# A change to a kernel

A Trainium2 kernel in raw Bass. Each change is traced through the code before it is run; then its result is given, and at the end why.

## The inputs

From the reference program:

~~~python
D_MODEL = 1024
BATCH = 1
SEQ = 512
DEPTH = 2
EPS = 1e-6
HEAD_DIM = 64
BRANCH_W = 512
N_BRANCH = 4
HG_HEADS = 8
HG_DK = 64
HG_DV = 64
HG_CHUNK = 64
MLA_HEADS = 8
MLA_Q_RANK = 256
MLA_KV_RANK = 128
MLA_NOPE = 64
MLA_ROPE = 32
MLA_V = 64
ROPE_BASE = 10000.0
MAX_POS_OFFSET = 4096
DIFF_HEADS = 4
DIFF_QK = 64
DIFF_V = 128
SWA_Q_HEADS = 8
SWA_KV_HEADS = 2
SWA_WINDOW = 128
Q_BLOCK = 128
N_EXPERTS = 16
N_GROUPS = 4
TOP_K = 2
D_FF_EXPERT = 256
IN_SPLITS = (
    HG_HEADS * HG_DK, HG_HEADS * HG_DK, HG_HEADS * HG_DV, HG_HEADS * HG_DV,
    MLA_Q_RANK, MLA_KV_RANK, MLA_ROPE,
    DIFF_HEADS * 2 * DIFF_QK, DIFF_HEADS * 2 * DIFF_QK, DIFF_HEADS * DIFF_V,
    SWA_Q_HEADS * HEAD_DIM, SWA_KV_HEADS * HEAD_DIM, SWA_KV_HEADS * HEAD_DIM,
    N_BRANCH * D_MODEL,
)
N_IN = sum(IN_SPLITS)
SPLIT_POINTS = tuple(sum(IN_SPLITS[:i + 1]) for i in range(len(IN_SPLITS) - 1))
kernel_name = 'hybrid_gated_hgrn2_mla_diff_swa_moe'
~~~

The reference program's inputs, by name, type and shape:

~~~text
x: float32 [1, 512, 1024]
c: float32 [1, 1024]
positions: int32 [1, 512]
ada_w: float32 [2, 1024, 6144]
ada_b: float32 [2, 6144]
norm_mix: float32 [2, 1024]
norm_ffn: float32 [2, 1024]
w_in: float32 [2, 1024, 8864]
hg_lb_logits: float32 [2, 512]
hg_onorm: float32 [2, 64]
mla_q_norm: float32 [2, 256]
mla_kv_norm: float32 [2, 128]
mla_w_uq: float32 [2, 256, 768]
mla_w_ukv: float32 [2, 128, 1024]
mla_qk_norm: float32 [2, 2, 96]
diff_qk_norm: float32 [2, 2, 64]
diff_lam: float32 [2, 4, 64]
diff_onorm: float32 [2, 128]
swa_qk_norm: float32 [2, 2, 64]
swa_sinks: float32 [2, 8]
w_branch: float32 [2, 4, 512, 1024]
w_out: float32 [2, 1024, 1024]
router_w: float32 [1024, 16]
router_bias: float32 [16]
moe_w_gate: float32 [2, 16, 1024, 256]
moe_w_up: float32 [2, 16, 1024, 256]
moe_w_down: float32 [2, 16, 256, 1024]
~~~

## The kernel

This version passes the check below. Parts that the changes do not touch are left out, as marked.

~~~python
import math
from contextlib import ExitStack, contextmanager
import numpy as np
import concourse.bass as bass
from concourse import mybir
from concourse.alu_op_type import AluOpType as ALU
F32, F32R, I32 = mybir.dt.float32, mybir.dt.float32r, mybir.dt.int32
ACT = mybir.ActivationFunctionType
AX = mybir.AxisListType.X
P = 128
D, S, DEPTH = 1024, 512, 2
NT, NC = S // P, D // P
# ... lines 13 to 22 left out
RING = 4
# ... lines 24 to 49 left out
NCOLP = 6 * NC + 2 * NC
PRIMED = "emptied handed slot_used sq_used qk_used attn_used tile_used added params_used qs_ready split_used x_ready".split()
class Program:
    def __init__(self, eng, name, rate):
        self.eng, self.name, self.rate = eng, name, rate
        self.count, self.frames = {}, []
    def value(self, kind, sem, less=0):
# ... lines 57 to 59 left out
        for loop, i, before in self.frames:
# ... lines 61 to 69 left out
    def mark(self, sem, n=1):
        key = "seen", sem.name
        self.count[key] = self.count.get(key, 0) + n
    def next(self, sem, n=1):
        self.mark(sem, n)
        return self.value("seen", sem)
    def so_far(self, sem):
        return self.value("seen", sem)
    def gives(self, sem, n=1):
        key = "sent", sem.name
        self.count[key] = self.count.get(key, 0) + n
        return n
    def given(self, sem, less=0):
        return self.value("sent", sem, less)
# ... lines 84 to 177 left out
def param_count(l):
    return 48 + 16 * len(ROWS) + (32 if l == 0 else 0)
# ... lines 180 to 183 left out
def build(nc, a, out, rate):
    with ExitStack() as ctx:
# ... lines 186 to 193 left out
        X = sb("X", NC, S)
        H = sb("H", NC, S)
        M16 = sb("M16", 4096)
        Y = sb("Y", NB, NT, S)
# ... lines 198 to 201 left out
        SQKV = sb("SQKV", NT, 768)
        SC = sb("SC", 6, S)
        ident = sb("ident", P)
        ones = sb("ones", P)
# ... lines 206 to 210 left out
        pcols = sb("pcols", P)
        colT = sb("colT", NCOLP)
        mod = sb("mod", 6 * NC)
# ... lines 214 to 251 left out
        weigh = sb("weigh", 2, NT)
# ... lines 253 to 260 left out
        ps = ctx.enter_context(nc.psum_tensor("ps", [P, 8, 512], F32))
        def signal(name):
            return ctx.enter_context(nc.semaphore(name))
        def signals(name, n=2):
            return [signal(f"{name}{i}") for i in range(n)]
        filled, emptied, handed = (signals(n, 8) for n in ("filled", "emptied", "handed"))
        slot_loaded, slot_used = (signals(n, RING) for n in ("slot_loaded", "slot_used"))
        (sq_ready, sq_used, d_ready, e_ready, qs_ready, ks_ready, qk_used, attn_used, tile_used,
         added, split_used, high_ready, split_ready) = (signals(n) for n in (
             "sq_ready", "sq_used", "d_ready", "e_ready", "qs_ready", "ks_ready", "qk_used",
             "attn_used", "tile_used", "added", "split_used", "high_ready", "split_ready"))
        place_loaded, over_loaded = signals("place_loaded", SLOTS), signals("over_loaded", AHEAD)
# ... lines 273 to 281 stand in the diff
        (inputs_loaded, seteven_loaded, params_loaded, out_stored) = (signal(n) for n in (
            "inputs_loaded", "seteven_loaded", "params_loaded", "out_stored"))
        gates_stored, gates_loaded = signals("gates_stored"), signals("gates_loaded")
        vector_step, scalar_step, pool_step = (
            signal(n) for n in ("vector_step", "scalar_step", "pool_step"))
        (constants_ready, setup_ready, tables_ready, gates_done, gates_copied, gates_ready,
         gates_used, stage_done, x_spilled, x_back, even_loaded, odd_loaded,
         params_used, lamsum_ready, lamexp_ready, h_ready, decay_step, log_ready,
# ... lines 290 to 296 stand in the diff
             "params_used", "lamsum_ready", "lamexp_ready", "h_ready",
             "decay_step", "log_ready", "k_ready",
# ... lines 299 to 305 stand in the diff
        x_dram = nc.dram_tensor("x_cols", (P, NC * S), F32).ap()
        y_dram = nc.dram_tensor("y_rows", (2 * S, D), F32).ap()
        block = ctx.enter_context(nc.Block())
# ... lines 309 to 311 left out
        def bank(b, n=512):
            return ps[:, b, 0:n]
        def bank3(b, k, n):
            return ps[:, b, 0:k * n].rearrange("p (k n) -> p k n", k=k)
        def tt(t):
            return slice(t * P, (t + 1) * P)
        def heads(ap, n):
            return ap.rearrange("p (h d) -> p h d", h=n)
        def flat(ap):
            return ap.rearrange("p a b -> p (a b)")
# ... lines 322 to 325 left out
        def half(ap, j, a):
# ... lines 327 to 341 left out
        sqkv = flat(SQKV[:, :, :])
# ... lines 343 to 348 left out
        sc = flat(SC[:, :, :])
# ... lines 350 to 390 left out
        where_both = sc[:, 2 * S:2 * S + 4 * NT * BLOCKS].rearrange("p (f n b) -> p f n b", f=2, b=BLOCKS)
        place_of, whole = heads(sc[:, 5 * S:5 * S + 2 * NT * NE], 2), heads(sc[:, 5 * S + 128:5 * S + 320], 3)
        over = sc[:, 5 * S + 320:5 * S + 320 + EXTRA * NE]
        iota_i = nc.alloc_sbuf_tensor_at("iota_i", [P, P], I32, offset=place["SC"])
        gated = [sc[:, i * S:i * S + FF] for i in range(2)]
        hidden = [sc[:, i * S + FF:(i + 1) * S] for i in range(2)]
        hidden_T = heads(sc[:, 4 * S:4 * S + FF], 2)
        y_rows = flat(CM[:, :, :])[:, 0:D], spare[:, 0:D]
        y_two = [heads(flat(Y[:, t]), 2) for t in range(NT)]
# ... lines 400 to 405 stand in the diff
            return SQKV[:, t, 0:512].rearrange("p (a g d) -> p g a d", a=4, g=2)[:, u]
        def norm_of(step, t):
            if step == "hg_norm":
                return hgO[:, t], SC[:, 0], HEADS, HD
            if step == "c_norm":
                w, at = ((QR, 0), (KVR, QR))[t]
                return CM[:, :, at:at + w], sc[:, 0:NT * w], NT, w
            if step == "up":
                return qk_tile[t % 2], sc[:, 0:1536], 2 * HEADS, QKD
# ... lines 415 to 420 left out
        def _(eng):
            p = Program(eng, "sp", rate)
            def alone():
                eng.sem_inc(waited, 1)
# ... lines 425 to 454 left out
            def rows_of_ada(l, section, i, to, sem):
                w = layer("ada_w", l).rearrange("(k p) n -> p k n", p=P)
                eng.dma_start(heads(to, 2), w[:, 2 * i:2 * i + 2, bass.ds(section * D, D)]).then_inc(sem, p.gives(sem, 16))
            def row_load(l, i):
                rows_of_ada(l, 1, i, late_ada[i], row_loaded[i])
            def params(l):
                eng.wait_ge(params_used, p.so_far(params_used))
# ... lines 462 to 482 left out
            for l in range(DEPTH):
# ... lines 484 to 493 left out
                def late(i):
                    for u in range(2):
                        w = layer("ada_w", l).rearrange("(k p) n -> p k n", p=P)
                        eng.dma_start(heads(late_ada[i % 2 * 2 + u], NC),
                                      w[:, :, bass.ds(4 * D + (2 * i + u) * 256, 256)]).then_inc(
                            (even_loaded, odd_loaded)[i % 2], p.gives((even_loaded, odd_loaded)[i % 2], 16))
                FIRST = dict(hf="hf", hq="hq", hi="hi", hg="hg", cq="cq", ckv="ckv", c="dq", d="sq", gate="gate")
                for key in RING_ORDER:
# ... lines 502 to 510 left out
                    if kind == "ada":
                        if i >= RING:
                            ada_load(l, key)
                    elif kind == "branch":
                        if i >= 4:
                            eng.wait_ge(gates_used, p.next(gates_used))
# ... lines 517 to 523 stand in the diff
                        if i == 3:
                            for n in range(2):
                                eng.wait_ge(gates_stored[n], p.given(gates_stored[n]))
                                alone()
# ... lines 528 to 567 left out
                for t in range(NT):
                    eng.wait_ge(h_copied, p.next(h_copied, 2))
                    alone()
                    eng.dma_start(hd[:, t], h_tok[t]).then_inc(h_stored, p.gives(h_stored, 16))
                for b, m in RELEASES:
                    p.mark(expert_used)
                    if b + AHEAD < BLOCKS and SEQ[b + AHEAD] < NE:
                        eng.wait_ge(expert_used, p.so_far(expert_used))
                        alone()
                        expert(b + AHEAD, m)
                if l + 1 < DEPTH:
                    done_at = p.so_far(expert_used) - len(RELEASES) + 1
                    for i in range(RING - 1):
                        eng.wait_ge(expert_used, done_at + last_use({j: at for at, j in slot_ring.items()}[
# ... lines 582 to 602 left out
        def _(eng):
# ... lines 604 to 606 left out
            def alone():
                eng.sem_inc(waited, 1)
            owed = []
            def later(sem):
                owed.append(sem)
            def free(b):
                eng.wait_ge(emptied[b], p.so_far(emptied[b]))
                eng.wait_ge(handed[b], p.so_far(handed[b]))
            def mm(o, lhsT, rhs, start=True, stop=True, last=False, transpose=False):
                if transpose:
                    ins = nc.tensor.transpose(o, lhsT, rhs)
                else:
                    ins = nc.tensor.matmul(o, lhsT, rhs, start=start, stop=stop)
                if owed and not last:
                    ins.then_inc(owed[0], p.gives(owed.pop(0)))
                return ins
            def turn(o, src, k=P, last=False):
                return mm(o, src, ident[0:k, 0:k], last=last, transpose=True)
# ... lines 625 to 627 left out
            def warm(n, b):
                free(b)
                for _ in range(n):
                    mm(bank(b, 2 * P), ident[:, :], flat(lmask[:, 0:2]))
# ... lines 632 to 645 left out
            def product(b, w, m, ready=None):
                for k in range(NC):
                    if ready is not None:
                        eng.wait_ge(act_ready, ready[k])
# ... lines 650 to 653 left out
            def tokens(key, n=256, banks=(0, 2, 1, 3), order=range(NT)):
# ... lines 655 to 662 left out
                for sem in used:
                    later(sem)
            def features(key, banks, ready=None):
# ... lines 666 to 677 left out
                for sem in used:
                    later(sem)
            def gates(kind, n, units):
# ... lines 681 to 686 left out
                for at in range(lo, hi):
# ... lines 688 to 695 left out
                    if k == NC - 1:
                        ins.then_inc(gates_done, p.gives(gates_done))
                        if c % 2:
                            for sem in used:
                                later(sem)
            eng.wait_ge(ident_ready, p.next(ident_ready))
            eng.wait_ge(inputs_loaded, p.next(inputs_loaded, 64))
            for c in range(NC):
                b = 2 + c % 2
                free(b)
                for t in range(NT):
                    last = t == NT - 1
                    ins = turn(ps[:, b, tt(t)], xin[:, t, tt(c)], last=last)
                    if last:
                        ins.then_inc(filled[b], p.gives(filled[b]))
# ... lines 711 to 716 stand in the diff
                eng.wait_ge(sq_ready[c % 2], p.next(sq_ready[c % 2]))
                ins = mm(bank(2), ones[:, :], SC[:, c % 2], c == 0, c == NC - 1, last=True)
                if c == NC - 1:
                    ins.then_inc(filled[2], p.gives(filled[2]))
                    p.mark(handed[2])
                    later(sq_used[c % 2])
                else:
                    ins.then_inc(sq_used[c % 2], p.gives(sq_used[c % 2]))
            def y_turn(src, br):
                for t in range(NT):
# ... lines 727 to 730 left out
                    else:
                        eng.wait_ge(emptied[t % 2], p.so_far(emptied[t % 2]))
# ... lines 733 to 893 left out
            def section(b, s=0):
                free(b)
                eng.wait_ge(summed, p.next(summed))
                for m in range(NC):
                    last = m == NC - 1
                    ins = mm(ps[:, b, m:m + 1], acc[s][:, tt(m)], ones[:, 0:1], last=last)
                    if last:
                        ins.then_inc(filled[b], p.gives(filled[b]))
                        p.mark(emptied[b])
            def mod_part(n, ks=range(2)):
                w = heads(late_ada[n], 2)
                if ks[0] == 0:
                    if n == 0:
                        free(7)
                        free(6)
                    eng.wait_ge(row_loaded[n], p.next(row_loaded[n], 16))
                for k in ks:
                    c = 2 * n + k
                    for half in range(2):
                        b, last = 7 - half, c == NC - 1
                        ins = mm(ps[0:1, b, :], cact[:, c:c + 1], w[:, k, half * 512:(half + 1) * 512], c == 0, last,
                                 last=last)
                        if last:
                            ins.then_inc(filled[b], p.gives(filled[b]))
                            p.mark(emptied[b])
            def row_section(b):
                free(b)
                for half in range(2):
                    eng.wait_ge(emptied[7 - half], p.so_far(emptied[7 - half]))
                    for m in range(4 * half, 4 * half + 4):
                        last = m == NC - 1
                        ins = mm(ps[:, b, m:m + 1], mod_row[:, tt(m)], ones[0:1, 0:1], last=last)
                        if last:
                            ins.then_inc(filled[b], p.gives(filled[b]))
                            p.mark(emptied[b])
            def do(step, i):
# ... lines 930 to 961 left out
                elif step == "swa_turn":
                    eng.wait_ge(gained, p.next(gained, 4))
                    for t in range(NT):
# ... lines 965 to 972 left out
                        turn(ps[:, 3, 0:P], SQKV[:, t, 512:640], last=True).then_inc(
# ... lines 974 to 986 left out
            mod_part(0)
            mod_part(1)
            free(2)
            eng.wait_ge(summed, p.next(summed))
            for t in range(NT):
                ins = mm(ps[:, 2, tt(t)], ones[:, :], diag[:, tt(t)], last=t == NT - 1)
            ins.then_inc(filled[2], p.gives(filled[2]))
            p.mark(handed[2])
# ... lines 995 to 1012 stand in the diff
                    features(("hf", u), (0, 1), ready if u == 0 else None)
                for u in range(2):
                    features(("hq", u), ((2, 3), (6, 7))[u])
# ... lines 1016 to 1021 left out
                warm(6, 5)
# ... lines 1023 to 1034 left out
                for b in (2, 3):
                    eng.wait_ge(emptied[b], p.so_far(emptied[b]))
# ... lines 1037 to 1053 left out
                for u in range(4):
# ... lines 1055 to 1062 left out
                    for sem in used:
                        later(sem)
# ... lines 1065 to 1129 left out
                def gate_up(j):
                    i = j % 2
                    eng.wait_ge(act_ready, p.next(act_ready, 6))
                    if j >= 2:
                        eng.wait_ge(hidden_ready[i], p.so_far(hidden_ready[i]))
# ... lines 1135 to 1143 left out
                def hidden_turn(j):
                    i = j % 2
                    eng.wait_ge(hidden_ready[i], p.so_far(hidden_ready[i]))
                    if j:
                        eng.wait_ge(hidden_copied, p.so_far(hidden_copied))
                    for k in range(2):
                        ins = turn(ps[:, 3, tt(k)], hidden[i][:, k::2], last=k == 1)
                    ins.then_inc(hidden_turned, p.gives(hidden_turned))
                    p.mark(hidden_copied)
                def down(j):
                    s = (3 * j + 2) % SLOTS
                    w = heads(experts[s], 2)
                    eng.wait_ge(hidden_copied, p.so_far(hidden_copied))
                    if SEQ[j] < NE:
                        eng.wait_ge(place_loaded[s], p.next(place_loaded[s], 16))
                    for f in range(2):
                        if j:
                            eng.wait_ge(y_ready[f], p.so_far(y_ready[f]))
# ... lines 1162 to 1164 left out
                        ins.then_inc(down_done[f], p.gives(down_done[f]))
# ... lines 1166 to 1174 left out
                    if j:
                        down(j - 1)
                    if j < BLOCKS:
                        hidden_turn(j)
# ... lines 1179 to 1205 stand in the diff
            for t in range(NT):
                for f in range(2):
                    free(f)
                    for k in range(4):
                        last = k == 3
                        ins = turn(ps[:, f, tt(k)], X[:, 4 * f + k, tt(t)], last=last)
# ... lines 1212 to 1215 left out
        def _(eng):
            p = Program(eng, "act", rate)
            def split_high(key, parts=None):
                j, n = ring_place(l, key)
                i, m = split_place(l, key)
                size, at = split_size(key), 0
                if parts is None or parts == 0:
                    eng.wait_ge(slot_loaded[j], 64 * (n + 1))
                    eng.wait_ge(split_used[i], m + 1)
                if parts is not None:
                    size, at = SLOT // 4, SLOT // 4 * parts
                act(high[i][:, at:at + size], ring[:, j, at:at + size], ACT.Copy).then_inc(
                    high_ready[i], p.gives(high_ready[i], 4 if parts is None else 1))
            def acts_high(src, dst, after=None):
                for x, y in zip(src, dst):
                    if after is not None:
                        eng.wait_ge(after, p.next(after))
                    act(y, x, ACT.Copy).then_inc(act_high, p.gives(act_high))
# ... lines 1234 to 1247 left out
            for c in range(NC):
                b = 2 + c % 2
                eng.wait_ge(filled[b], p.next(filled[b]))
                act(X[:, c], bank(b), ACT.Copy).then_inc(emptied[b], p.gives(emptied[b]))
# ... lines 1252 to 1255 left out
            for t in range(NT):
                act(flat(H[:, 2 * t:2 * t + 2]), xin[:, t], ACT.Square, accum_out=ssq[:, t:t + 1]).then_inc(
                    squares_ready, p.gives(squares_ready))
            eng.wait_ge(setup_ready, p.next(setup_ready))
            act(lbw[:, 1], lbw[:, 1], ACT.Exp, scale=-1.0).then_inc(scalar_step, p.gives(scalar_step))
# ... lines 1261 to 1272 left out
            def feature_norm(ready=False):
                for c in range(NC):
                    i = c % 2
                    if ready:
                        if c == 2:
                            split_high(("out", 3))
                        eng.wait_ge(handed[i], p.next(handed[i]))
                    eng.wait_ge(sq_used[i], p.so_far(sq_used[i]))
                    p.mark(sq_used[i])
                    act(SC[:, i], X[:, c], ACT.Square).then_inc(sq_ready[i], p.gives(sq_ready[i]))
                mean_root()
            def mean_root():
                eng.wait_ge(filled[2], p.next(filled[2]))
                act(SC[:, 2], bank(2), ACT.Ln, scale=1.0 / D, bias=consts[:, 0:1]).then_inc(
                    scalar_step, p.gives(scalar_step))
                eng.wait_ge(scalar_step, p.given(scalar_step))
                act(SC[:, 2], SC[:, 2], ACT.Exp, scale=-0.5).then_inc(handed[2], p.gives(handed[2]))
# ... lines 1290 to 1348 left out
            def do(step_, i):
# ... lines 1350 to 1362 left out
                elif step_ == "c_turn":
                    for t in range(NT):
                        b = 2 + t % 2
                        eng.wait_ge(filled[b], p.next(filled[b]))
                        act(cT[:, 0:3, tt(t)], bank3(b, 3, P), ACT.Copy).then_inc(
                            emptied[b], p.gives(emptied[b]))
                elif step_ == "up":
                    qk = heads(qk_tile[i % 2], 2 * HEADS)
                    eng.wait_ge(tile_used[i % 2], p.so_far(tile_used[i % 2]))
                    p.mark(tile_used[i % 2])
                    for f in range(2):
                        eng.wait_ge(filled[6 + f], p.next(filled[6 + f]))
                        kv = bank3(6 + f, 4, P)
                        act(qk[:, HEADS + 4 * f:HEADS + 4 * f + 4, 0:NOPE], kv[:, :, 0:NOPE], ACT.Copy).then_inc(
                            scalar_step, p.gives(scalar_step))
                        eng.wait_ge(scalar_step, p.given(scalar_step))
                        act(heads(mlaV[:, i, f * 256:(f + 1) * 256], 4), kv[:, :, NOPE:], ACT.Copy).then_inc(
# ... lines 1380 to 1382 left out
                elif step_ == "turn":
                    for f in range(4):
# ... lines 1385 to 1389 left out
                        act(dst, bank3(b, 4, P)[0:QKD], ACT.Copy).then_inc(sem, p.gives(sem))
                elif step_ == "dif_turn":
                    for t in range(NT):
                        for f in range(2):
                            eng.wait_ge(filled[2 + f], p.next(filled[2 + f]))
                            act((difQ, difK)[f][:, :, tt(t)], bank3(2 + f, 4, P), ACT.Copy).then_inc(
                                emptied[2 + f], p.gives(emptied[2 + f]))
                elif step_ == "swa_turn":
                    for t in range(NT):
                        eng.wait_ge(filled[2], p.next(filled[2]))
                        act(swaQ[:, :, tt(t)], bank3(2, 4, P), ACT.Copy).then_inc(
                            emptied[2], p.gives(emptied[2]))
                        eng.wait_ge(filled[3], p.next(filled[3]))
                        act(swaK[:, tt(t)], bank(3, P), ACT.Copy).then_inc(emptied[3], p.gives(emptied[3]))
                elif step_ == "sweep":
                    sweep(i)
                if (step_, i) in AFTER:
                    split_high(AFTER[step_, i])
            for l in range(DEPTH):
                if l == 0:
                    mean_root()
                    eng.dma_start(x_dram, flat(X[:, :, :])).then_inc(x_spilled, p.gives(x_spilled, 16))
                    eng.wait_ge(setup_ready, p.next(setup_ready))
                    act(sinT[:, :, :], angk[:, 0], ACT.Sin).then_inc(tables_ready, p.gives(tables_ready))
                    act(cosT[:, :, :], angk[:, 1], ACT.Sin).then_inc(tables_ready, p.gives(tables_ready))
# ... lines 1415 to 1425 stand in the diff
                eng.wait_ge(x_spilled, p.given(x_spilled))
                shift(0, H_hi, act_high)
                for u in range(2):
                    split_high(("hq", u))
                L, fb, kf = flat(hgO), flat(hgB), flat(hgK)
# ... lines 1431 to 1433 left out
                act(L, L, ACT.Exp, scale=-1.0).then_inc(scalar_step, p.gives(scalar_step))
# ... lines 1435 to 1442 left out
                act(L, L, ACT.Exp, scale=-1.0).then_inc(scalar_step, p.gives(scalar_step))
# ... lines 1444 to 1446 left out
                for c in range(4):
                    b = (2, 3, 6, 7)[c]
                    eng.wait_ge(filled[b], p.next(filled[b]))
                    act(hgQ[:, c], bank(b), ACT.Silu).then_inc(emptied[b], p.gives(emptied[b]))
# ... lines 1451 to 1453 left out
                for u in range(2):
                    for t in range(NT):
                        b = 2 + t % 2
                        eng.wait_ge(filled[b], p.next(filled[b]))
                        act(TM[:, t, 512 + u * 256:512 + (u + 1) * 256], bank(b, 256), ACT.Silu).then_inc(
# ... lines 1459 to 1469 left out
                for pr in range(4):
                    for j in range(9):
# ... lines 1472 to 1478 left out
                        else:
                            eng.wait_ge(ks_ready[i], p.so_far(ks_ready[i]))
                            eng.wait_ge(qs_ready[i], p.so_far(qs_ready[i]))
                            act(hgE[i], hgB[:, pr], ACT.Exp).then_inc(e_ready[i], p.gives(e_ready[i]))
                        if j == 3:
# ... lines 1484 to 1486 left out
                            act(KdT[pr % 2], bank3(2, 4, P), ACT.Copy).then_inc(emptied[2], p.gives(emptied[2]))
# ... lines 1488 to 1531 left out
                def token_rows(t):
                    for f in range(2):
                        eng.wait_ge(filled[2 + f], p.next(filled[2 + f]))
                        act(h_tok[t][:, f * 512:(f + 1) * 512], bank(2 + f), ACT.Copy).then_inc(
# ... lines 1536 to 1538 left out
                act(rt[:, 0], bank(7, NT * NE), ACT.Copy).then_inc(handed[7], p.gives(handed[7]))
                for t in range(1, NT):
                    token_rows(t)
                def turn_copy(j):
                    for f in range(2):
                        eng.wait_ge(turned[f], p.next(turned[f]))
                        act(rows_hi[j % 2][:, 4 * f:4 * f + 4], bank3((2, 0)[f], 4, P), ACT.Copy).then_inc(
                            act_high, p.gives(act_high))
                def pair_high(j):
# ... lines 1548 to 1553 left out
                    for q in range(4):
                        act(piece(pair_hi[j % 2], q), piece(pair_w[j % AHEAD], q), ACT.Copy).then_inc(
# ... lines 1556 to 1562 left out
                for j in range(BLOCKS + 1):
# ... lines 1564 to 1566 left out
                    if j < BLOCKS:
                        eng.wait_ge(gate_up_done[i], p.next(gate_up_done[i]))
                        act(gated[i], ps[:, 4 + i, 0:FF], ACT.Silu).then_inc(silu_ready, p.gives(silu_ready))
                    if j + 1 < BLOCKS:
                        turn_copy(j + 1)
                    if j:
                        k = (j - 1) % 2
                        eng.wait_ge(down_done[0], p.next(down_done[0]))
                        if j >= 3:
                            eng.wait_ge(y_stored[k], p.next(y_stored[k], 16))
                        act(y_rows[k][:, 0:512], bank(6), ACT.Copy).then_inc(y_ready[0], p.gives(y_ready[0]))
                    if j < BLOCKS:
                        eng.wait_ge(hidden_turned, p.next(hidden_turned))
# ... lines 1580 to 1592 stand in the diff
                    out_stored, p.gives(out_stored, 16))
            eng.wait_ge(out_stored, p.given(out_stored))
        @block.vector
        def _(eng):
            p = Program(eng, "dve", rate)
            def acts_low(src, dst, hi):
                for x, y, h in zip(src, dst, hi):
                    eng.wait_ge(act_high, p.next(act_high))
                    v.tensor_tensor(y, x, h.bitcast(F32), ALU.subtract).then_inc(act_ready, p.gives(act_ready))
            def ada(section, u, s=0, ks=range(NC), l=None):
# ... lines 1603 to 1608 left out
                if u == 2 and ks[-1] == NC - 1:
                    for j, n in places:
                        eng.wait_ge(slot_used[j], n + 2)
                    v.tensor_copy(done[:, s:s + 1], acc[s][:, 0:1]).then_inc(summed, p.gives(summed))
            def ada_late(i, ks):
# ... lines 1614 to 1618 left out
                if ks[-1] == NC - 1 and i % 2:
                        eng.wait_ge(vector_step, p.given(vector_step))
                        v.tensor_copy(done[:, 0:1], acc[0][:, 0:1]).then_inc(summed, p.gives(summed))
# ... lines 1622 to 1636 left out
            def split_low(key, parts=None):
                j = ring_place(l, key)[0]
                i, m = split_place(l, key)
                size, at = split_size(key), 0
                if parts is not None:
                    size, at = SLOT // 4, SLOT // 4 * parts
                eng.wait_ge(high_ready[i], 4 * m + (4 if parts is None else parts + 1))
                ins = v.tensor_tensor(low[j][:, at:at + size], ring[:, j, at:at + size],
                                      high[i][:, at:at + size].bitcast(F32), ALU.subtract)
                if parts is None or parts == 3:
                    ins.then_inc(split_ready[i], p.gives(split_ready[i]))
            def section(b, s):
                eng.wait_ge(filled[b], p.next(filled[b]))
                v.tensor_tensor(mod[:, bass.ds(s, NC)], bank(b, NC), colT[:, bass.ds(s, NC)], ALU.add).then_inc(
                    emptied[b], p.gives(emptied[b]))
# ... lines 1652 to 1656 left out
            def alone():
                eng.sem_inc(waited, 1)
# ... lines 1659 to 1738 left out
            def feature_norm(scale_at, norm_at, low=False):
                v.scalar_tensor_tensor(out=gain[:, :], in0=mod[:, scale_at:scale_at + NC], scalar=1.0,
                                            in1=colT[:, norm_at:norm_at + NC], op0=ALU.add, op1=ALU.mult).then_inc(
                    vector_step, p.gives(vector_step))
                eng.wait_ge(vector_step, p.given(vector_step))
                for c in range(NC):
                    v.scalar_tensor_tensor(out=H[:, c], in0=X[:, c], scalar=gain[:, c:c + 1], in1=SC[:, 2],
                                           op0=ALU.mult, op1=ALU.mult).then_inc(scaled, p.gives(scaled))
                    if low and c:
                        h_low(c - 1)
                if low:
                    h_low(NC - 1)
# ... lines 1751 to 1869 left out
            def do(step_, i):
# ... lines 1871 to 1887 left out
                elif step_ == "up":
                    qk = heads(qk_tile[i % 2], 2 * HEADS)
                    eng.wait_ge(tile_used[i % 2], p.so_far(tile_used[i % 2]))
# ... lines 1891 to 1895 left out
                    for f in range(2):
                        eng.wait_ge(filled[f], p.next(filled[f]))
                        v.tensor_copy(qk_tile[i % 2][:, f * 384:(f + 1) * 384], bank(f, 384)).then_inc(
# ... lines 1899 to 1904 left out
                elif step_ == "section":
                    section(4, i * NC)
                elif step_ == "sweep":
                    sweep(i)
                if (step_, i) in AFTER:
# ... lines 1910 to 1918 stand in the diff
                v.tensor_copy(lbc[:, :], pick(lbt[:, :, :], l)).then_inc(vector_step, p.gives(vector_step))
                eng.wait_ge(vector_step, p.given(vector_step))
# ... lines 1921 to 1930 stand in the diff
                fb = hgB
                for c in range(4):
                    eng.wait_ge(filled[c % 2], p.next(filled[c % 2]))
                    v.tensor_copy(fb[:, c], bank(c % 2)).then_inc(emptied[c % 2], p.gives(emptied[c % 2]))
                    if c == 1:
                        split_low(("hq", 0))
                eng.wait_ge(emptied[0], p.given(emptied[0]))
                eng.wait_ge(emptied[1], p.given(emptied[1]))
                v.tensor_scalar(flat(hgK), flat(fb), -1.0, 0.0, ALU.mult, ALU.min).then_inc(
# ... lines 1940 to 1950 left out
                v.tensor_tensor(flat(fb), flat(fb), flat(hgO), ALU.subtract).then_inc(
# ... lines 1952 to 1957 left out
                v.memset(flat(DQK[:, 0:2]), 0.0).then_inc(vector_step, p.gives(vector_step))
                v.memset(DQK[:, 3], 0.0).then_inc(vector_step, p.gives(vector_step))
                v.memset(flat(Y[:, 0, 2:4]), 0.0).then_inc(vector_step, p.gives(vector_step))
# ... lines 1961 to 2189 left out
                def add_mixed(t):
                    eng.wait_ge(mixed_turned[t % 2], p.next(mixed_turned[t % 2]))
                    for c in range(NC):
                        ins = v.scalar_tensor_tensor(out=X[:, c, tt(t)], in0=ps[:, 4 * (t % 2) + c // 4, tt(c % 4)],
                                                     scalar=mod[:, 5 * NC + c:5 * NC + c + 1], in1=X[:, c, tt(t)],
                                                     op0=ALU.mult, op1=ALU.add)
                    sem = x_ready if t == NT - 1 else mixed_used
                    ins.then_inc(sem, p.gives(sem))
# ... lines 2198 to 2277 left out
                v.tensor_copy(over_i[:, :], over_e[:, 0]).then_inc(routed, p.gives(routed))
# ... lines 2279 to 2283 left out
                v.tensor_copy(find_i[:, :], find[:, 1]).then_inc(routed, p.gives(routed))
                def turn_low(j):
                    for f in range(2):
                        at = slice(4 * f, 4 * f + 4)
                        eng.wait_ge(act_high, p.next(act_high))
# ... lines 2289 to 2291 left out
                def pair_low(j):
                    for q in range(4):
                        eng.wait_ge(act_high, p.next(act_high))
# ... lines 2295 to 2299 left out
                for j in range(BLOCKS + 1):
# ... lines 2301 to 2303 left out
                    if j < BLOCKS:
                        eng.wait_ge(silu_ready, p.next(silu_ready))
# ... lines 2306 to 2309 left out
                    if j:
                        k = (j - 1) % 2
                        eng.wait_ge(down_done[1], p.next(down_done[1]))
# ... lines 2313 to 2331 stand in the diff
                    eng.wait_ge(filled[f], p.next(filled[f]))
                    v.tensor_copy(xin[:, t, f * 512:(f + 1) * 512], bank(f)).then_inc(
                        (emptied, handed)[f][f], p.gives((emptied, handed)[f][f]))
        @block.gpsimd
        def _(eng):
# ... lines 2337 to 2339 left out
            def alone():
                eng.sem_inc(waited, 1)
# ... lines 2342 to 2345 left out
            eng.memset(ident[:, :], 0.0).then_inc(pool_step, p.gives(pool_step))
# ... lines 2347 to 2349 left out
            eng.memset(ones[:, :], 1.0).then_inc(pool_step, p.gives(pool_step))
# ... lines 2351 to 2377 left out
            eng.iota(wrow_i[:, :], pattern=[[NE * P, DEPTH]], base=0, channel_multiplier=1).then_inc(
# ... lines 2379 to 2500 left out
~~~

## The check

Each version is built for the chip and then run in the instruction-level simulator with its race detector on. The run must end, and the outputs must be finite and agree with the reference within bounds. A version can fail by a data race, a semaphore race, a deadlock, NaN or inf, wrong values, a read of memory that it has not written, or a refusal by the build. The simulator fills memory that was never written with NaN and refuses most reads of bytes that still belong to an earlier tile.

## Change 1, to the kernel above

~~~diff
--- before.py
+++ after.py
@@ -273,9 +273,9 @@
         row_loaded = [place_loaded[s] for s in ROW_PLACES]
         early_loaded = [place_loaded[s] for s in EARLY_PLACES]
         (rows_gathered, rows_used, turned, gate_up_done, hidden_ready, down_done,
-         y_ready, y_stored, mixed, mixed_turned) = (signals(n) for n in (
+         y_ready, y_stored, mixed_turned) = (signals(n) for n in (
              "rows_gathered", "rows_used", "turned", "gate_up_done", "hidden_ready",
-             "down_done", "y_ready", "y_stored", "mixed", "mixed_turned"))
+             "down_done", "y_ready", "y_stored", "mixed_turned"))
         y_loaded, lifted = signals("y_loaded", NT), signals("lifted")
         c_loaded = signal("c_loaded")
         ident_ready = signal("ident_ready")
@@ -290,7 +290,7 @@
          k_ready, b_ready, qin_ready, edec_ready, squares_ready,
          sums_ready, rms_ready, gained, rowmax_ready, probs_ready, x_ready,
          h_copied, h_stored,
-         routed, expert_used, silu_ready, hidden_turned, hidden_copied, first_scaled, mixed_used,
+         routed, expert_used, silu_ready, hidden_turned, hidden_copied, diag_ready, mods_filled, mixed_used,
          scaled, summed, act_high, act_ready) = (signal(n) for n in (
              "constants_ready", "setup_ready", "tables_ready", "gates_done", "gates_copied",
              "gates_ready", "gates_used", "stage_done", "x_spilled", "x_back", "even_loaded", "odd_loaded",
@@ -299,7 +299,7 @@
              "b_ready", "qin_ready", "edec_ready", "squares_ready", "sums_ready", "rms_ready",
              "gained", "rowmax_ready", "probs_ready", "x_ready",
              "h_copied", "h_stored", "routed", "expert_used", "silu_ready", "hidden_turned",
-             "hidden_copied", "first_scaled", "mixed_used", "scaled", "summed", "act_high", "act_ready"))
+             "hidden_copied", "diag_ready", "mods_filled", "mixed_used", "scaled", "summed", "act_high", "act_ready"))
         waited = signal("waited")
         h_dram = nc.dram_tensor("h_rows", (S, D), F32).ap()
         gate_dram = nc.dram_tensor("gate_logits", (GATES // 4, P, 4, S), F32).ap()
@@ -400,6 +400,9 @@
         acc = spare[:, 0:D], sc[:, 4 * S:]
         mod_row = spare[0:1, 0:D]
         diag = sc[:, 2 * S:3 * S]
+        weigh_diag = sqkv[:, D:2 * D].rearrange("p (r t s) -> p r t s", r=2, t=NT)
+        x_tile = [heads(sc[:, i * D:(i + 1) * D], NC) for i in range(2)]
+        x_spill = x_dram.rearrange("p (c s) -> p c s", c=NC)
         def swa_cols(t, u):
             if u == 2:
                 return SQKV[:, t, 512:768]
@@ -517,7 +520,7 @@
                             alone()
                             gate_load(i - 2)
                         if i == 4:
-                            eng.wait_ge(x_spilled, p.next(x_spilled, 16))
+                            eng.wait_ge(x_spilled, p.next(x_spilled, 64 if l else 16))
                             alone()
                             eng.dma_start(flat(X[:, :, :]), x_dram).then_inc(x_back, p.gives(x_back, 16))
                         load(key, branch(i), l)
@@ -711,6 +714,27 @@
                         p.mark(emptied[b])
             eng.wait_ge(constants_ready, p.next(constants_ready))
             eng.wait_ge(tables_ready, p.next(tables_ready))
+            def tile_square_sum(t):
+                if t == 0:
+                    free(2)
+                eng.wait_ge(sq_ready[t % 2], p.next(sq_ready[t % 2]))
+                for c in range(NC):
+                    ins = mm(ps[:, 2, tt(t)], ones[:, :], x_tile[t % 2][:, c], c == 0, c == NC - 1, last=c == NC - 1)
+                if t == NT - 1:
+                    ins.then_inc(filled[2], p.gives(filled[2]))
+                    p.mark(handed[2])
+                    later(sq_used[t % 2])
+                else:
+                    ins.then_inc(sq_used[t % 2], p.gives(sq_used[t % 2]))
+            def next_mods():
+                eng.wait_ge(summed, p.next(summed))
+                for m in range(NC):
+                    mm(ps[:, 3, NCOLP + m:NCOLP + m + 1], acc[1][:, tt(m)], ones[:, 0:1])
+                for half in range(2):
+                    eng.wait_ge(emptied[7 - half], p.so_far(emptied[7 - half]))
+                for m in range(NC):
+                    ins = mm(ps[:, 3, NCOLP + NC + m:NCOLP + NC + m + 1], mod_row[:, tt(m)], ones[0:1, 0:1], last=m == NC - 1)
+                ins.then_inc(mods_filled, p.gives(mods_filled))
             def square_sum(c):
                 if c == 0:
                     free(2)
@@ -995,18 +1019,15 @@
             mod_part(2)
             mod_part(3)
             for l in range(DEPTH):
-                free(0)
-                eng.wait_ge(params_loaded, p.next(params_loaded, param_count(l)))
-                alone()
-                turn(ps[:, 0, 0:NCOLP], pcols[0:NCOLP, :], k=NCOLP, last=True).then_inc(
-                    filled[0], p.gives(filled[0]))
-                p.mark(emptied[0])
-                if l:
-                    for c in range(NC):
-                        square_sum(c)
-                    warm(3, 5)
-                row_section(0)
-                section(1, 1)
+                if l == 0:
+                    free(0)
+                    eng.wait_ge(params_loaded, p.next(params_loaded, param_count(l)))
+                    alone()
+                    turn(ps[:, 0, 0:NCOLP], pcols[0:NCOLP, :], k=NCOLP, last=True).then_inc(
+                        filled[0], p.gives(filled[0]))
+                    p.mark(emptied[0])
+                    row_section(0)
+                    section(1, 1)
                 warm(5, 5)
                 ready = [p.next(h_ready) for _ in range(NC)]
                 for u in range(2):
@@ -1179,27 +1200,39 @@
                 for f in range(2):
                     eng.wait_ge(y_ready[f], p.so_far(y_ready[f]))
                     alone()
+                eng.wait_ge(diag_ready, p.next(diag_ready))
                 if l + 1 < DEPTH:
                     for i in ROW_PLACES:
                         p.mark(place_loaded[i], loads(i))
-                    mod_part(0)
-                    mod_part(1)
+                    for n in range(RING):
+                        mod_part(n)
+                    eng.wait_ge(params_loaded, p.next(params_loaded, param_count(l + 1)))
+                    alone()
+                    turn(ps[:, 3, 0:NCOLP], pcols[0:NCOLP, :], k=NCOLP, last=True).then_inc(
+                        mods_filled, p.gives(mods_filled))
+                else:
+                    warm(20, 2)
                 for t in range(NT):
-                    warm(((20, 2, 2, 2), (6, 0, 0, 0))[l + 1 < DEPTH][t], 2)
-                    if l + 1 < DEPTH and t:
-                        mod_part(*((2, (0, 1)), (3, (0,)), (3, (1,)))[t - 1])
-                    eng.wait_ge(mixed[t % 2], p.next(mixed[t % 2]))
+                    if l + 1 == DEPTH and t:
+                        warm(2, 2)
+                    eng.wait_ge(y_loaded[t], p.next(y_loaded[t], 16))
                     if t >= 2:
                         eng.wait_ge(mixed_used, p.next(mixed_used))
-                    for f in range(2):
-                        b = 4 * (t % 2) + f
-                        for k in range(4):
-                            c = 4 * f + k
-                            ins = turn(ps[:, b, tt(k)], y_two[t][:, 1, tt(c)], last=f == 1 and k == 3)
+                    for c in range(NC):
+                        for r in range(2):
+                            ins = mm(ps[:, 4 * (t % 2) + c // 4, tt(c % 4)], y_two[t][:, r, tt(c)], weigh_diag[:, r, t],
+                                     r == 0, r == 1, last=(c, r) == (NC - 1, 1))
                     ins.then_inc(mixed_turned[t % 2], p.gives(mixed_turned[t % 2]))
+                    if l + 1 < DEPTH and t == 2:
+                        tile_square_sum(0)
                 p.mark(mixed_used)
                 p.mark(x_ready)
-                warm(4, 2)
+                if l + 1 < DEPTH:
+                    next_mods()
+                    for t in range(1, NT):
+                        tile_square_sum(t)
+                else:
+                    warm(4, 2)
                 eng.wait_ge(x_ready, p.so_far(x_ready))
                 alone()
                 settle()
@@ -1415,11 +1448,18 @@
                     row_copy()
                 else:
                     exp_and_ln()
-                    eng.wait_ge(x_ready, p.so_far(x_ready))
-                    eng.dma_start(x_dram, flat(X[:, :, :])).then_inc(x_spilled, p.gives(x_spilled, 16))
                     row_copy()
-                    feature_norm()
-                for u in range(2):
+                    for t in range(NT):
+                        sem, i = x_ready if t == NT - 1 else mixed_used, t % 2
+                        eng.wait_ge(sem, p.next(sem))
+                        eng.wait_ge(sq_used[i], p.so_far(sq_used[i]))
+                        p.mark(sq_used[i])
+                        act(x_tile[i], X[:, :, tt(t)], ACT.Square).then_inc(sq_ready[i], p.gives(sq_ready[i]))
+                        eng.dma_start(x_spill[:, :, tt(t)], X[:, :, tt(t)]).then_inc(x_spilled, p.gives(x_spilled, 16))
+                        if t == NT - 2:
+                            split_high(("hf", 0))
+                    mean_root()
+                for u in range(1 if l else 0, 2):
                     split_high(("hf", u))
                 if l == 0:
                     exp_and_ln()
@@ -1580,13 +1620,9 @@
                         act(hidden_T, bank3(3, 2, P), ACT.Copy).then_inc(hidden_copied, p.gives(hidden_copied))
                 for k in range(2):
                     p.mark(y_stored[k], 16)
-                eng.wait_ge(routed, p.next(routed, 2))
-                p.mark(routed, 3)
-                for t in range(NT):
-                    eng.wait_ge(y_loaded[t], p.next(y_loaded[t], 16))
-                    act(y_two[t][:, 0], y_two[t][:, 0], ACT.Copy, scale=weigh[:, 0, t:t + 1]).then_inc(
-                        first_scaled, p.gives(first_scaled))
-                p.mark(x_ready)
+                if l + 1 < DEPTH:
+                    eng.wait_ge(y_stored[1], p.so_far(y_stored[1]))
+                p.mark(routed, 5)
             for t in range(NT):
                 eng.wait_ge(handed[1], p.next(handed[1]))
                 eng.dma_start(out.rearrange("b (t p) d -> p (b t) d", p=P)[:, t], xin[:, t]).then_inc(
@@ -1910,9 +1946,13 @@
                     split_low(AFTER[step_, i])
             for l in range(DEPTH):
                 at_layer = l
-                eng.wait_ge(filled[0], p.next(filled[0]))
-                v.tensor_copy(colT[:, :], bank(0, NCOLP)).then_inc(emptied[0], p.gives(emptied[0]))
-                eng.wait_ge(emptied[0], p.given(emptied[0]))
+                if l == 0:
+                    eng.wait_ge(filled[0], p.next(filled[0]))
+                    v.tensor_copy(colT[:, :], bank(0, NCOLP)).then_inc(emptied[0], p.gives(emptied[0]))
+                    eng.wait_ge(emptied[0], p.given(emptied[0]))
+                else:
+                    eng.wait_ge(mods_filled, p.next(mods_filled))
+                    v.tensor_copy(colT[:, :], bank(3, NCOLP)).then_inc(vector_step, p.gives(vector_step))
                 eng.wait_ge(params_loaded, p.next(params_loaded, param_count(l)))
                 v.tensor_copy(lic[:, :], pick(litab[:, :, :], l)).then_inc(vector_step, p.gives(vector_step))
                 eng.wait_ge(vector_step, p.given(vector_step))
@@ -1921,10 +1961,16 @@
                 p.mark(filled[6])
                 p.mark(filled[7])
                 split_low(("hf", 0))
-                for s in (1, 0):
-                    section(1 - s, s * NC)
-                for b in range(2):
-                    eng.wait_ge(emptied[b], p.given(emptied[b]))
+                if l == 0:
+                    for s in (1, 0):
+                        section(1 - s, s * NC)
+                    for b in range(2):
+                        eng.wait_ge(emptied[b], p.given(emptied[b]))
+                else:
+                    eng.wait_ge(mods_filled, p.next(mods_filled))
+                    v.tensor_tensor(mod[:, 0:2 * NC], ps[:, 3, NCOLP:NCOLP + 2 * NC], colT[:, 0:2 * NC], ALU.add).then_inc(
+                        vector_step, p.gives(vector_step))
+                    eng.wait_ge(vector_step, p.given(vector_step))
                 eng.wait_ge(handed[2], p.next(handed[2]))
                 feature_norm(NC, 48, low=True)
                 split_low(("hf", 1))
@@ -2313,19 +2359,20 @@
                         if j >= 3:
                             eng.wait_ge(y_stored[k], p.next(y_stored[k], 16))
                         v.tensor_copy(y_rows[k][:, 512:1024], bank(1)).then_inc(y_ready[1], p.gives(y_ready[1]))
+                    if j == 1:
+                        eng.wait_ge(h_stored, p.next(h_stored, 16 * NT))
+                        eng.wait_ge(routed, p.given(routed))
+                        for t in range(NT):
+                            for r in range(2):
+                                ins = v.tensor_scalar(weigh_diag[:, r, t], ident[:, :], weigh[:, r, t:t + 1], None, ALU.mult)
+                        ins.then_inc(diag_ready, p.gives(diag_ready))
                 for k in range(2):
                     p.mark(y_stored[k], 16)
                 if l + 1 < DEPTH:
                     for u in (0, 2):
                         ada(0, u, 1, l=l + 1)
                 for t in range(NT):
-                    eng.wait_ge(first_scaled, p.next(first_scaled))
-                    v.scalar_tensor_tensor(out=y_two[t][:, 1], in0=y_two[t][:, 1], scalar=weigh[:, 1, t:t + 1],
-                                           in1=y_two[t][:, 0], op0=ALU.mult, op1=ALU.add).then_inc(
-                        mixed[t % 2], p.gives(mixed[t % 2]))
-                    if t:
-                        add_mixed(t - 1)
-                add_mixed(NT - 1)
+                    add_mixed(t)
                 eng.wait_ge(x_ready, p.given(x_ready))
             for t in range(NT):
                 for f in range(2):
~~~

### Trace

1. Hunks in order.
- Semaphores: `mixed` and `first_scaled` go; `diag_ready` and `mods_filled` arrive.
- New views: `weigh_diag` = `sqkv[:, 1024:2048]`, `x_tile` = `sc[:, 0:1024]` and `sc[:, 1024:2048]`, `x_spill` over `x_dram`.
- SP: the `x_spilled` wait counts 64 for l=1.
- PE: `tile_square_sum` (bank 2) and `next_mods` (bank 3, columns 64 to 79).
- PE layer head: params turn, `row_section`, `section` only at l=0; `square_sum` loop and `warm(3, 5)` removed.
- PE layer tail: `diag_ready` wait, four `mod_part`, params turn into bank 3, mixing by matmul into banks 0,1,4,5.
- ACT layer 1 head: per-tile Square and spill DMA, `split_high(("hf", 0))` moved.
- ACT tail: scaling loop removed, `y_stored[1]` wait added.
- DVE head: `colT` and `mod` from bank 3 under `mods_filled`.
- DVE: `weigh_diag` built at j==1; tail is `add_mixed(t)` alone.

2. Counts. `x_spilled`: ACT gives 16 at l=0 and 4×16 at l=1, total 80. SP waits 16, then 80; ACT waits `p.given` = 80. `mods_filled`: PE gives 1 on the turn and 1 in `next_mods`; DVE waits 1, then 2. `diag_ready`: one given and one awaited per layer. `routed`: ACT marked 2+3, now 5. All balance.

3. ACT's `mixed_used` and `x_ready` waits. `add_mixed` gives `mixed_used` at t=0,1,2 and `x_ready` at t=3. ACT waits `p.next(mixed_used)` = 1,2,3, one per tile, since `mixed_used` is not in `PRIMED`. `x_ready` is primed; the removed `p.mark(x_ready)` followed by `so_far` equals the new `p.next(x_ready)`, so the value is unchanged. The priming lines are left out.

4. Is there a cycle among the engines at the end of layer 0? PE: `mod_part(0..3)` need `row_loaded` from SP, which waits on `expert_used`, all given earlier. Mix t=0,1 need `y_loaded`. Mix t=2 waits `mixed_used` 1 from `add_mixed(0)`, which follows the `ada` calls on DVE. `tile_square_sum(0)` waits `sq_ready[0]` from ACT. ACT reaches that Square after `row_copy()`, whose body is left out; banks 7 and 6 are filled by `mod_part(3)`, now ahead of all mixing. `next_mods` waits `summed` from `ada` and `emptied[7]`, `emptied[6]`. `tile_square_sum(3)` needs `x_ready` from `add_mixed(3)`, which needs mix t=3, already issued. No cycle appears. The SP position of the layer 1 `params` call is left out.

5. `sq_used` pairing. ACT t=2 waits `sq_used[0]` for the increment on the last matmul of `tile_square_sum(0)`; t=3 waits for that of tile 1. Tile 2 gives directly; tile 3 gives through `later`, settled afterwards. Two gives and two marks per semaphore. Reuse of `x_tile[i]` is therefore ordered behind its reader.

6. Bank 2. `free(2)` precedes tile 0. Each tile opens a group with `c == 0` on its own 128 columns, one after another. The Trainium skill, "PSUM — Partial Sum Buffer", states that a first matmul clears the written-bits of the bank and not the data, so finished columns survive. Between tile 0 and tile 1 only banks 4,5 and 3 are written. `mean_root` reads after `filled[2]`. In the mix, each column block gets r=0 start and r=1 stop back to back, and the result y0ᵀ·diag(w0) + y1ᵀ·diag(w1) has the layout the old turn gave.

7. `weigh_diag`. DVE writes all eight blocks at j==1, behind `h_stored` 64 and its own `routed` total, which covers a `weigh` written before those increments. PE reads after `diag_ready`. The layer 1 rewrite follows `add_mixed(3)` of layer 0, behind `mixed_turned`. Whether expert or `h_tok` buffers alias `sqkv[:, 1024:2048]` is in lines left out.

8. `x_tile` against earlier SC users. `gated` and `hidden` occupy `sc[0:1024]`; their last PE read is `hidden_turn`, which ACT follows through `hidden_turned`. `acc[1]` starts at 2048, clear of both tiles. `x_tile[1]` spans `SC[:, 2]` and `SC[:, 3]`; `mean_root` overwrites `SC[:, 2]` only after `filled[2]`, carried by the last matmul that reads `x_tile[1]`. That wait closes the overlap.

9. Banks 0,1,4,5 for the mix, and `y_two`. The `y_ready` waits precede everything, and t≥2 waits `mixed_used`. PE now waits `y_loaded[t]` itself. The params turn into bank 3 follows the last `hidden_copied` wait in `down`, so ACT has left that bank.

10. Bank 3 between the turn and the `next_mods` writes: is the DVE read kept apart from PE? The turn gives `mods_filled` = 1 before mixing starts. DVE runs `add_mixed(0..3)`, waits `x_ready` given, enters l=1, passes `mods_filled` ≥ 1 at once and issues `v.tensor_copy(colT[:, :], bank(3, NCOLP))`. This read is ordered after mix t=3 through `mixed_turned[1]`. PE, after mix t=3, calls `next_mods`, which writes `ps[:, 3, 64:72]` and `ps[:, 3, 72:80]` on all 128 partitions. Its waits are `summed`, given by DVE before `add_mixed(0)`, and `emptied[7]`, `emptied[6]` for the row copy. None comes after the `colT` copy, whose only increment is `vector_step`, which PE never awaits. In the other direction DVE waits `mods_filled` 2 only after that copy. The PE writes and the DVE read thus both follow mix t=3 and nothing orders them against each other.

11. Do disjoint columns (0:64 against 64:80) excuse it? The same page says two engines on one bank and quadrant collide even at different addresses, and gives the rule to guard by bank. In time, `next_mods` is 16 short matmuls while `add_mixed(3)` is eight DVE instructions, so PE usually ends first; that is speed, not ordering, and the second eight matmuls sit behind the `emptied` waits. The pair is an unordered bank conflict on every schedule.

12. Remaining places. The removed ACT wait on `y_loaded[t]` also ordered ACT after whatever preceded those loads; only `y_stored[1]` replaces it, and what `row_copy` into `spare` needs beyond that is left out. The later PE write of bank 3 by `features(("hq", 0), (2, 3))` follows `h_ready`, which comes after DVE's `mod` add. The spill DMA of `X[:, :, tt(t)]` waits on that tile's semaphore and moves 512-byte runs. Operands are SBUF inputs with fp32 PSUM outputs; the `mod` add takes one PSUM input. DVE's new `h_stored` wait counts 64 per layer, matching SP's four stores.

13. Weighing. Counts balance, no cycle shows, and the arithmetic matches. The printed lines show one fault: DVE's `colT` read of bank 3 against the `next_mods` writes to bank 3 at the end of layer 0. The residual doubt is whether the detector judges PSUM by bank or by byte. The forecast is a data race, a PSUM bank conflict on bank 3.

Verdict before the run: it fails with a data race (chance of passing: 40 in 100).

### Result

The version failed with a data race.

~~~text
PsumBankConflict: PSUM bank conflict (core 0): DVE READ(ps) and the earlier PE WRITE(ps) both use PSUM bank 3, partitions 0-31, and nothing orders them: the earlier instruction is PE instruction #4931 and engine DVE is only synchronized with PE instructions through #4923.
Prior Instruction I-7981 :  PE Matmult out=[dt.float32@ps_set+1607:[[4096, 128], [1, 1]]] in=[dt.float32@ones_set:[[128, 128], [1, 1]], dt.float32@SC_set+2944:[[3072, 128], [1, 128]]] start_tensor_calc=True stop_tensor_calc=True tile_size=(128, 128) tile_position=(0, 0) 
Current Instruction I-20907 : DVE TensorCopy wait:S[mods_filled]>=1 out=[dt.float32@colT_set:[[64, 128], [1, 64]]] in=[dt.float32@ps_set+1536:[[4096, 128], [1, 64]]]  update:S[vector_step]++1
~~~

## Trying a fix

Steps 10 and 11 found this fault. PE #4931 writes offset 1607 = 1536 + 64 + 7, the eighth `acc[1]` column in `next_mods`; DVE, synchronized only through #4923, reads bank 3 into `colT` after `mods_filled` 1. The copy must await count 2, which follows every `next_mods` write.

~~~diff
--- before.py
+++ after.py
@@ -1952,5 +1952,5 @@
                     eng.wait_ge(emptied[0], p.given(emptied[0]))
                 else:
-                    eng.wait_ge(mods_filled, p.next(mods_filled))
+                    eng.wait_ge(mods_filled, p.next(mods_filled, 2))
                     v.tensor_copy(colT[:, :], bank(3, NCOLP)).then_inc(vector_step, p.gives(vector_step))
                 eng.wait_ge(params_loaded, p.next(params_loaded, param_count(l)))
@@ -1968,5 +1968,4 @@
                         eng.wait_ge(emptied[b], p.given(emptied[b]))
                 else:
-                    eng.wait_ge(mods_filled, p.next(mods_filled))
                     v.tensor_tensor(mod[:, 0:2 * NC], ps[:, 3, NCOLP:NCOLP + 2 * NC], colT[:, 0:2 * NC], ALU.add).then_inc(
                         vector_step, p.gives(vector_step))
~~~

Count 2 comes from the last matmul of `next_mods`, so both DVE reads of bank 3 follow all its writes, and PE returns to the bank only after `h_ready`. The total stays 2. No cycle shows: `next_mods` needs `summed`, given earlier, and ACT's row copy, which likely waits on nothing at the DVE layer head. The remaining risk is a later fault that this early stop hid, such as an alias of `x_tile` or `weigh_diag` in left-out lines. Chance of passing: 80 in 100.

The patched version passed the check.

The pass confirms that awaiting count 2 closes the bank 3 conflict and that no later fault stops the run; the patched version was not run on a chip. It is a cure, and gives up the overlap of the `colT` copy with `next_mods`. "The copy must await count 2" is too strong: PE could instead wait for the copy before `next_mods`. The forecast's remark on ACT's row copy guessed at left-out lines, as its "likely" says. Its sentence that PE returns to the bank only after `h_ready` rests on left-out lines too: the body of `features` is not printed, and the wait printed in `product` is on `act_ready`.

## Why change 1 failed

The rule comes from the Trainium skill, "PSUM — Partial Sum Buffer": two engines on one bank and quadrant collide even at disjoint columns, so the guard goes by bank and quadrant, or more simply by bank.

In the original kernel the turn's bank 0 was guarded by `emptied[0]`: `free(b)` in `row_section` held PE's next writes until DVE had copied `colT`.

On a chip, if the two overlap, that page gives a collision error and mostly wrong reads (not run).

The trace in hindsight. Steps 10 and 11 decided it and hold: the first named the pair of accesses, the second supplied the bank rule. The counts recompute: `x_spilled` 16+64 = 80, `mods_filled` 1 then 2. The result settles step 13's doubt for two engines in PSUM: the detector judges such a pair by bank and partitions, not by byte. Steps 3, 4, 7 and 12 rested partly on left-out lines (priming, `row_copy`, the `params` position, aliases of `sqkv[:, 1024:2048]`, the wait in `features`); the patched version leaves the code of those accesses unchanged and passes, so the simulator raises nothing there, which says nothing about the chip.

To carry over. When a change packs several results into different columns of one PSUM bank and signals them separately, check, for each reader on another engine, that it waits for the last matmul into the quadrants of that bank which it reads, or that the later matmuls there wait for the read.
